# A change to a kernel

A Trainium2 kernel in Tile for eight cores. Each change is traced through the code before it is run; then its result is given, and at the end why.

## The inputs

From the reference program:

~~~python
D_MODEL = 1024
BATCH = 1
SEQ = 512
DEPTH = 2
N_META = 16
EXPAND = 2
D_INNER = EXPAND * D_MODEL
N_A = DEPTH // 2
N_B = DEPTH - N_A
GLA_HEADS = 4
GLA_DK_TOTAL = D_INNER // 2
GLA_HEAD_K = GLA_DK_TOTAL // GLA_HEADS
GLA_HEAD_V = D_INNER // GLA_HEADS
GLA_GATE_RANK = 16
GLA_GATE_NORMALIZER = 16.0
GLA_CHUNK = 16
GLA_IN_COLS = 2 * GLA_DK_TOTAL + D_INNER + GLA_GATE_RANK + D_INNER
FOX_HEADS = 16
FOX_HEAD_DIM = D_INNER // FOX_HEADS
FOX_BLOCK = 128
FOX_IN_COLS = 2 * D_INNER
KV_COLS = 2 * D_INNER + FOX_HEADS
RMS_EPS = 1e-6
NEG_INF = -1e30
kernel_name = "gla_fox_yoco_meta_hybrid"
_drawn_inputs = setup_float32
def setup_float32(seed: int = 0) -> dict:
    key = jax.random.key(0)
    ks = jax.random.split(key, 16)
    f32 = jnp.float32
    nrm = lambda k, shape, scale: jax.random.normal(k, shape, f32) * scale
    return {
        "x": nrm(ks[0], (BATCH, SEQ, D_MODEL), 1.0),
        "meta_tokens": nrm(ks[1], (N_META, D_MODEL), 1.0),
        "norm_g": 1.0 + nrm(ks[2], (DEPTH, D_MODEL), 0.02),
        "gla_w_in": nrm(ks[3], (N_A, D_MODEL, GLA_IN_COLS), D_MODEL ** -0.5),
        "gla_w_gate_up": nrm(ks[4], (N_A, GLA_GATE_RANK, GLA_DK_TOTAL), GLA_GATE_RANK ** -0.5),
        "gla_b_gate": nrm(ks[5], (N_A, GLA_DK_TOTAL), 0.02),
        "gla_head_norm_g": 1.0 + nrm(ks[6], (N_A, GLA_HEAD_V), 0.02),
        "gla_w_out": nrm(ks[7], (N_A, D_INNER, D_MODEL), 0.5 * D_INNER ** -0.5),
        "kv_norm_g": 1.0 + nrm(ks[8], (D_MODEL,), 0.02),
        "fox_w_kv": nrm(ks[9], (D_MODEL, KV_COLS), D_MODEL ** -0.5),
        "fox_b_forget": nrm(ks[10], (FOX_HEADS,), 0.02),
        "fox_w_in": nrm(ks[11], (N_B, D_MODEL, FOX_IN_COLS), D_MODEL ** -0.5),
        "fox_w_out": nrm(ks[12], (N_B, D_INNER, D_MODEL), 0.5 * D_INNER ** -0.5),
        "final_norm_g": 1.0 + nrm(ks[13], (D_MODEL,), 0.02),
    }
def setup_float32(seed=0):
    import zlib
    import numpy as np
    out = dict(_drawn_inputs(seed))
    spreads = {}
    factors = {'norm_g': 4.274,
     'gla_b_gate': 8.0,
     'gla_head_norm_g': 8.0,
     'kv_norm_g': 8.0,
     'fox_b_forget': 8.0,
     'final_norm_g': 2.746}
    for name, (base, spread) in spreads.items():
        noise = np.random.default_rng([zlib.crc32(name.encode()), seed]).standard_normal(out[name].shape)
        drawn = base * np.exp(spread * noise) if base else spread * noise
        out[name] = __import__('jax').numpy.asarray(drawn.astype(out[name].dtype))
    for name, factor in factors.items():
        out[name] = (out[name] * factor).astype(out[name].dtype)
    return out
def setup_inputs():
    return {k: jnp.asarray(v).astype(jnp.bfloat16) for k, v in setup_float32(0).items()}
~~~

## The kernel

This version passes the check below. Parts that the changes do not touch are left out, as marked.

~~~python
# ... lines 1 to 3 stand in the diff
import concourse.tile as tile
from concourse import mybir
ACT = mybir.ActivationFunctionType
ALU = mybir.AluOpType
BF = mybir.dt.bfloat16
F16 = mybir.dt.float16
F32 = mybir.dt.float32
U16 = mybir.dt.uint16
L = 528
HALF = 264
N = 88
M = 11
# ... lines 16 to 26 left out
QI, QD, QL32, QL64 = 0, N, 2 * N, 2 * N + 32
KD, KL64, KL32 = 2 * N + 56, 3 * N + 56, 3 * N + 120
ETOT = 3 * N + 152
# ... lines 30 to 32 left out
    cum = (j <= i).astype(np.float64)
# ... lines 34 to 43 left out
    rem = np.zeros((128, N))
# ... lines 45 to 47 left out
    off, cols, o = {}, [], 0
# ... lines 49 to 73 left out
    t[0, N + np.arange(16), np.arange(16)] = 1.0
    t[1, :, N] = 1.0
    return t.reshape(256, N + 1).astype(np.float16)
def _own_table():
    t = np.zeros((8, 128, 2 * M))
    m = np.arange(M)
    for c in range(8):
# ... lines 81 to 86 stand in the diff
    V, S, T, G = nc.vector, nc.scalar, nc.tensor, nc.gpsimd
    S.preload_act_table_set("natural_log_exp_and_others")
    o16, c16 = _consts16()
    o32, c32 = _consts32()
    d16 = nc.inline_tensor(c16, name="c16")
    d32 = nc.inline_tensor(c32, name="c32")
# ... lines 93 to 99 stand in the diff
        PS = ctx.enter_context(tc.psum_pool(name="ps", bufs=1))
        def bank(shape, dt=F32):
            return PS.tile(shape, dt, tag="mm", name="mm", bufs=8)
        cid = nc.sync.partition_id()
        head = cid // 2
        half = cid % 2
        xin = ins["x"]
        def q_sync(dst, src):
            nc.sync.dma_start(out=dst, in_=src)
        def wload(dst, src):
            nc.sync.dma_start(out=dst, in_=src.rearrange("(k p) c -> p k c", p=128))
        xt = [P.tile([N + 16, 1024], BF, name="x0"), P.tile([N, 1024], BF, name="x1"), P.tile([N, 1024], BF, name="x2")]
        S.dma_start(out=xt[0][N:N + 16, :], in_=ins["meta_tokens"][:, :])
        q_sync(xt[0][16:N, :], xin[0, bass.ds(half * 264, 72), :])
        q_sync(xt[0][0:16, :], xin[0, bass.ds(half * 248, 16), :])
        gw = ins["gla_w_in"]
        wk = P.tile([128, 8, 256], BF, name="wk", tag="wk")
        wq = P.tile([128, 8, 256], BF, name="wq", tag="wq")
        wv = P.tile([128, 8, 512], BF, name="wv", tag="wv")
        wr = P.tile([128, 8, 512], BF, name="wr", tag="wr")
        wg = P.tile([128, 8, 16], BF, name="wg")
        rows1 = P.tile([16, 128], BF, name="rows1")
        rows = P.tile([20, 128], BF, name="rows")
        kbf = P.tile([128, 128 + N], BF, name="kbf")
        hsel = P.tile([128, N + 1], F16, name="hsel")
        k16 = P.tile([128, c16.shape[1]], F16, name="k16")
        wup = P.tile([17, 256], BF, name="wup")
        k32 = P.tile([128, c32.shape[1]], F32, name="k32")
        S.dma_start(out=rows1[:], in_=ins["norm_g"][:, :].flatten().rearrange("(k p) -> k p", p=128))
# ... lines 129 to 139 stand in the diff
        G.dma_start(out=rows[0:8, :], in_=ins["kv_norm_g"][:].rearrange("(k p) -> k p", p=128))
        G.dma_start(out=rows[8:16, :], in_=ins["final_norm_g"][:].rearrange("(k p) -> k p", p=128))
        G.dma_start(out=rows[16:20, :], in_=ins["gla_head_norm_g"][:, :].flatten().rearrange("(k p) -> k p", p=128))
        wload(wq[:], gw[0, :, bass.ds(head * 256, 256)])
        q_sync(k32[:], d32[:, :])
        wload(wr[:, 0:4], gw[0, 0:512, bass.ds(head * 512 + 4112, 512)])
        wload(wr[:, 4:8], gw[0, 512:1024, bass.ds(head * 512 + 4112, 512)])
        wo1 = P.tile([128, 4, 1024], BF, name="wo1")
        nc.sync.dma_start(out=wo1[:], in_=ins["gla_w_out"][0, :, :].rearrange("(k p) c -> p k c", p=128))
        xo = [P.tile([N + M, 1024], BF, name="xo0"), P.tile([2 * M, 1024], BF, name="xo1"), P.tile([2 * M, 1024], BF, name="xo2")]
        q_sync(xo[0][0:16, :], ins["meta_tokens"][:, :])
        q_sync(xo[0][16:N, :], xin[0, 0:72, :])
        q_sync(xo[0][N:N + M, :], xin[0, bass.ds(cid * M + 248, M), :])
# ... lines 153 to 158 left out
        w2k = P.tile([128, 8, 256], BF, name="w2k")
        w2v = P.tile([128, 8, 258], BF, name="w2v")
        w2q = P.tile([128, 8, 256], BF, name="w2q")
        w2r = P.tile([128, 8, 256], BF, name="w2r")
# ... lines 163 to 167 left out
        with nc.allow_non_contiguous_dma(reason="two forget columns"):
            wload(w2v[:, :, 256:258], kvw[:, bass.ds(cid * 2 + 4096, 2)])
        bf_row = P.tile([1, 2], BF, name="bf_row")
        q_sync(bf_row[:], ins["fox_b_forget"][:].rearrange("(o c) -> o c", o=1))
        wo2 = P.tile([128, 2, 1024], BF, name="wo2", tag="wk")
        nc.sync.dma_start(out=wo2[:], in_=ins["fox_w_out"][0, :, :].rearrange("(k p) c -> p k c", p=128))
        def c16v(name, n=None, m=None):
            o, w = o16[name]
            return k16[0:(n or 128), o:o + (m or w)]
        def c32v(name):
            o, w = o32[name]
            return k32[0:N, o:o + w]
        id16 = c16v("id")
        idb = kbf[:, 0:128]
# ... lines 182 to 205 stand in the diff
        ktl = []
        gtl = []
        for b in range(3):
            t = P.tile([128, 2, 5, N], BF, name="ktd%d" % b)
            G.memset(t[:], 0.0)
            ktl.append(t)
            t = P.tile([17, N], F16, name="gtx%d" % b)
            V.memset(t[:], 1.0)
            gtl.append(t)
        KT = P.tile([128, 2, L], F16, name="KT")
        QT = P.tile([128, 2, L], F16, name="QT")
        SR = P.tile([128, 2, L], F16, name="SR")
        XH = P.tile([128, 8, L], F16, name="XH", tag="wv")
        V2 = [P.tile([N, 256], F16, name="V2_%d" % t) for t in range(6)]
        FL = [P.tile([N, 2], F32, name="FL%d" % t) for t in range(6)]
        CB = P.tile([128, 2, L], F32, name="CB", tag="wq")
        h1 = [P.tile([128, 8, 2 * M], F32, name="h1_%d" % j) for j in range(3)]
        rs1 = P.tile([128, 8, 128], F16, name="rs1")
        rs2 = P.tile([128, 8, 128], F16, name="rs2")
        ra = [P.tile([N, 1024], F16, name="ra%d" % j) for j in range(3)]
        rb = [P.tile([128, 8, 8, 2, M], F16, name="rb%d" % j) for j in range(3)]
        rc = [P.tile([N, 1024], F16, name="rc%d" % t) for t in range(6)]
        rd = [P.tile([128, 8, 8, M], BF, name="rd%d" % t) for t in range(6)]
        shared = [t[:] for t in [rs1, rs2] + ra + rb + rc + rd]
        cc = ctx.enter_context(
            tc.collective(replica_groups=[list(range(8))], shared_outs=shared, sems=20))
        def send(dst, src, sem, **kw):
            n = cc.remote_dma_broadcast_einops(dst, src, remote_sem=cc.sems[sem], **kw)
            cc.wait_inc(cc.sems[sem], n, acquire=[dst])
# ... lines 235 to 392 stand in the diff
                if s == 1:
                    terms.append((kt[:, :, 4, :], ql32[:]))
                if s == 2:
                    terms.append((kt[:, :, 3, :], ql64[:]))
                cnt = 0
                for lt, rt in terms:
# ... lines 399 to 419 stand in the diff
                T.matmul(op[:, c, :], d["vs"][:, c * 128:(c + 1) * 128], d["at"][:], start=True, stop=False)
                if b:
                    for i in range(2):
# ... lines 423 to 645 stand in the diff
~~~

## The check

Each version is built for the chip and then run in the instruction-level simulator with its race detector on. The run must end, and the outputs must be finite and agree with the reference within bounds. A version can fail by a data race, a semaphore race, a deadlock, NaN or inf, wrong values, a read of memory that it has not written, or a refusal by the build. The simulator fills memory that was never written with NaN and refuses most reads of bytes that still belong to an earlier tile. Tile gives a tile its slot at its first write; tiles of one tag take their slots in the order in which the code first writes them, while other ready work may be reordered; a deadlock over slots is found when the kernel is built.

## Change 1, to the kernel above

~~~diff
--- before.py
+++ after.py
@@ -1,3 +1,4 @@
+from contextlib import ExitStack
 import numpy as np
 import ml_dtypes
 import concourse.bass as bass
@@ -81,6 +82,60 @@
         t[c, c * M + m, m] = 1.0
         t[c, N + m, M + m] = 1.0
     return t.reshape(1024, 2 * M).astype(ml_dtypes.bfloat16)
+class Plan:
+    HOP = 0.2
+    def __init__(self, arrivals, resources):
+        self.free = {}
+        self.time = dict(arrivals)
+        self.res = {k: [0.0] * n for k, n in resources.items()}
+        self.chains = []
+    def add(self, gen, prio):
+        self.chains.append([prio, gen, 0.0, None, next(gen)])
+    def start(self, chain):
+        eng, dur, deps, acq, rel, sig = chain[4]
+        t = chain[2] + (self.HOP if chain[3] not in (None, eng) else 0.03)
+        t = max(t, self.free.get(eng, 0.0))
+        for d in deps:
+            if d not in self.time:
+                return None
+            t = max(t, self.time[d] + self.HOP)
+        need = {}
+        for a in acq:
+            need[a] = need.get(a, 0) + 1
+        for a, n in need.items():
+            if len(self.res[a]) < n:
+                return None
+            t = max(t, sorted(self.res[a])[n - 1] + self.HOP)
+        return t
+    def run(self):
+        while self.chains:
+            cand = [(self.start(c), i) for i, c in enumerate(self.chains)]
+            cand = [(t, i) for t, i in cand if t is not None]
+            assert cand, [c[4] for c in self.chains]
+            first = min(cand)[0]
+            t, i = min(((t, i) for t, i in cand if t <= first + 0.25), key=lambda x: (self.chains[x[1]][0], x[0]))
+            c = self.chains[i]
+            eng, dur, deps, acq, rel, sig = c[4]
+            end = t + dur
+            self.free[eng] = end
+            for a in acq:
+                self.res[a].sort()
+                self.res[a].pop(0)
+            for a in rel:
+                a, _, lag = a.partition("@")
+                self.res[a].append(end + float(lag or 0))
+            for a in sig:
+                a, _, lag = a.partition("@")
+                self.time[a] = end + float(lag or 0)
+            c[2], c[3] = end, eng
+            try:
+                c[4] = next(c[1])
+            except StopIteration:
+                self.chains.pop(i)
+def step(eng, dur, deps="", acq="", rel="", sig=""):
+    return eng, dur, deps.split(), acq.split(), rel.split(), sig.split()
+def pe(cols):
+    return cols / 2000.0
 def kernel(tc, ins, outs):
     nc = tc.nc
     out = outs[0]
@@ -93,7 +148,6 @@
     dbf = nc.inline_tensor(_constsbf(), name="cbf")
     dhalf = nc.inline_tensor(_half_table(), name="chalf")
     down = nc.inline_tensor(_own_table(), name="cown")
-    from contextlib import ExitStack
     with ExitStack() as ctx:
         P = ctx.enter_context(tc.sbuf_pool(name="persist", bufs=1))
         W = ctx.enter_context(tc.sbuf_pool(name="work", bufs=2))
@@ -129,11 +183,11 @@
         G.dma_start(out=kbf[:], in_=dbf[:, :])
         q_sync(hsel[:], dhalf[bass.ds(half * 128, 128), :])
         G.dma_start(out=wg[:], in_=gw[0, :, 4096:4112].rearrange("(k p) c -> p k c", p=128))
-        wload(wk[:], gw[0, :, bass.ds(head * 256 + 1024, 256)])
         G.dma_start(out=wup[0:16, :], in_=ins["gla_w_gate_up"][0, :, :])
         G.dma_start(out=wup[16:17, :], in_=ins["gla_b_gate"][:, :])
         q_sync(xt[1][:], xin[0, bass.ds(half * 264 + 72, N), :])
         q_sync(k16[:], d16[:, :])
+        wload(wk[:], gw[0, :, bass.ds(head * 256 + 1024, 256)])
         wload(wv[:, 0:4], gw[0, 0:512, bass.ds(head * 512 + 2048, 512)])
         wload(wv[:, 4:8], gw[0, 512:1024, bass.ds(head * 512 + 2048, 512)])
         q_sync(xt[2][:], xin[0, bass.ds(half * 264 + 160, N), :])
@@ -182,24 +236,19 @@
         negm = kbf[:, 128:128 + N]
         ones_bf = P.tile([128, 128], BF, name="ones_bf")
         V.memset(ones_bf[:], 1.0)
+        warm = P.tile([128, 512], BF, name="warm")
+        V.memset(warm[:], 1.0)
         ones_row = P.tile([1, 128], BF, name="ones_row")
         V.memset(ones_row[:], 1.0)
         epsc = P.tile([128, 1], F32, name="epsc")
         V.memset(epsc[:], EPS)
-        warm = P.tile([128, 512], BF, name="warm")
-        G.memset(warm[:], 1.0)
         wps = bank([128, 512])
-        for i in range(12):
+        for i in range(8):
             T.matmul(wps[:], ones_bf[:], warm[:], start=True, stop=True)
         gains = P.tile([128, 36], F32, name="gains")
         gps = bank([128, 16], BF)
         T.transpose(gps[:], rows1[:], idb[0:16, 0:16])
         V.tensor_copy(gains[:, 0:16], gps[:])
-        def more_gains():
-            gps2 = bank([128, 20], BF)
-            T.transpose(gps2[:], rows[:], idb[0:20, 0:20])
-            V.tensor_copy(gains[:, 16:36], gps2[:])
-            V.tensor_scalar_mul(ghead[:], gains[:, 32:36], 1.0 / 64.0)
         ghead = P.tile([128, 4], F32, name="ghead")
         sflag = P.tile([128, 1], F32, name="sflag")
         V.tensor_copy(sflag[:], hsel[:, N:N + 1])
@@ -235,158 +284,217 @@
         def rstd_from(dst, src, n, inv):
             S.activation(dst, src, ACT.Ln, bias=epsc[0:n, :], scale=inv)
             S.activation(dst, dst, ACT.Exp, bias=0.0, scale=-0.5)
-        def silu(dst, rp, shape, eng):
+        def silu(dst, rp, shape, eng, width, sig):
+            yield step("DVE", 0.07 + width * 1.04e-3, acq="sil", rel="ps")
             rcl = W.tile([128] + shape, F16, name="sil_r")
             V.tensor_scalar_max(rcl[:], rp, -80.0)
+            w = 0.1 + width * 0.83e-3
+            yield step("ACT", w)
             e = W.tile([128] + shape, F32, name="sil_e")
             S.activation(e[:], rcl[:], ACT.Exp, scale=-1.0)
+            yield step("ACT", w)
             S.activation(e[:], e[:], ACT.Ln, bias=1.0)
+            yield step("ACT", w)
             sg = W.tile([128] + shape, F16, name="sil_s")
             S.activation(sg[:], e[:], ACT.Exp, scale=-1.0)
+            if eng is V:
+                yield step("DVE", 0.07 + width * 0.55e-3, rel="sil", sig=sig)
+            else:
+                yield step("POOL", 0.1 + width * 2e-3, rel="sil", sig=sig)
             eng.tensor_mul(dst, rcl[:], sg[:])
-        def logsig(dst, src, shape, tag):
-            ab = W.tile(shape, F32, name=tag)
-            S.activation(ab[:], src, ACT.Abs)
-            S.activation(ab[:], ab[:], ACT.Exp, scale=-1.0)
-            S.activation(ab[:], ab[:], ACT.Ln, bias=1.0)
-            V.scalar_tensor_tensor(dst, src, 0.0, ab[:], op0=ALU.min, op1=ALU.subtract)
         B = [dict() for _ in range(3)]
+        def more_gains():
+            yield step("PE", 0.03, "rows", acq="ps")
+            gps2 = bank([128, 20], BF)
+            T.transpose(gps2[:], rows[:], idb[0:20, 0:20])
+            yield step("DVE", 0.18, rel="ps", sig="gains")
+            V.tensor_copy(gains[:, 16:36], gps2[:])
+            V.tensor_scalar_mul(ghead[:], gains[:, 32:36], 1.0 / 64.0)
         def prep(b):
             d = B[b]
             rows_n = N + 16 if b == 0 else N
+            if b == 0:
+                yield step("ACT", 1.04, "x0")
+            else:
+                yield step("DVE", 1.14, "x%d" % b)
             junk = W.tile([N + 16, 1024], BF, name="junk", tag="z")
-            rs = W.tile([N + 16, 1], F32, name="rs")
+            rs = P.tile([N + 16, 1], F32, name="xrs%d" % b)
             if b == 0:
                 S.activation(junk[0:rows_n, :], xt[b][:], ACT.Square, accum_out=rs[0:rows_n, :])
             else:
                 V.tensor_tensor_reduce(out=junk[0:rows_n, :], in0=xt[b][:], in1=xt[b][:], op0=ALU.mult, op1=ALU.add, scale=1.0, scalar=0.0, accum_out=rs[0:rows_n, :])
+            yield step("ACT", 0.45)
             rstd_from(rs[0:rows_n, :], rs[0:rows_n, :], rows_n, 1.0 / 1024.0)
-            dg = W.tile([N + 16, N], F16, name="dg")
+            yield step("DVE", 0.15, "hsel k16")
+            dg = P.tile([N + 16, N], F16, name="dg%d" % b)
             pick = hsel[0:rows_n, 0:N] if b == 0 else id16[0:N, 0:N]
             V.tensor_scalar_mul(dg[0:rows_n, :], pick, rs[0:rows_n, :])
             xn = P.tile([128, 8, N], F16, name="xn%d" % b)
+            d["xn"] = xn
+            yield step("PE", pe(704), acq="ps ps")
+            tps = []
             for a in range(2):
                 tp = bank([128, 4, N])
+                tps.append(tp)
                 for k in range(4):
                     c = a * 4 + k
                     T.matmul(tp[:, k, :], xt[b][:, c * 128:(c + 1) * 128], dg[0:rows_n, :], start=True, stop=True)
-                V.tensor_mul(xn[:, a * 4:a * 4 + 4, :], tp[:], gains[:, a * 4:a * 4 + 4].unsqueeze(2).broadcast_to([128, 4, N]))
-            d["xn"] = xn
+            for a in range(2):
+                yield step("DVE", 0.43, rel="ps", sig="xn%d" % b if a else "")
+                V.tensor_mul(xn[:, a * 4:a * 4 + 4, :], tps[a][:], gains[:, a * 4:a * 4 + 4].unsqueeze(2).broadcast_to([128, 4, N]))
+        def gate(b):
+            d = B[b]
+            yield step("PE", pe(704), "xn%d wg" % b, acq="ps")
+            xn = d["xn"]
             gp = bank([16, N])
             for k in range(8):
                 T.matmul(gp[:], wg[:, k, :], xn[:, k, :], start=k == 0, stop=k == 7)
+            yield step("ACT", 0.13, rel="ps")
             gt = gtl[b]
             S.copy(gt[0:16, :], gp[:])
+            yield step("PE", pe(256), "wup", acq="ps")
             lg = bank([N, 256])
             T.matmul(lg[:], gt[:], wup[:], start=True, stop=True)
+            yield step("ACT", 0.27)
+            ab = P.tile([N, 256], F32, name="ab%d" % b)
+            S.activation(ab[:], lg[:], ACT.Abs)
+            yield step("ACT", 0.33)
+            S.activation(ab[:], ab[:], ACT.Exp, scale=-1.0)
+            yield step("ACT", 0.33)
+            S.activation(ab[:], ab[:], ACT.Ln, bias=1.0)
+            yield step("DVE", 0.34, rel="ps", sig="la%d" % b)
             la = P.tile([N, 256], F16, name="la%d" % b)
-            logsig(la[:], lg[:], [N, 256], "ab")
+            V.scalar_tensor_tensor(la[:], lg[:], 0.0, ab[:], op0=ALU.min, op1=ALU.subtract)
             d["la"] = la
         def kk(b):
             d = B[b]
-            xn = d["xn"]
+            yield step("PE", pe(16 * N), "xn%d wk" % b, acq="ps")
             kp = bank([128, 2, N])
             for c in range(2):
                 for k in range(8):
-                    T.matmul(kp[:, c, :], wk[:, k, c * 128:(c + 1) * 128], xn[:, k, :], start=k == 0, stop=k == 7)
+                    T.matmul(kp[:, c, :], wk[:, k, c * 128:(c + 1) * 128], d["xn"][:, k, :], start=k == 0, stop=k == 7)
+            yield step("ACT", 0.2, rel="ps", sig="ks%d" % b)
             ks = P.tile([128, 2, N], F16, name="ks%d" % b)
             S.copy(ks[:], kp[:])
             d["ks"] = ks
         def vv(b):
             d = B[b]
-            xn = d["xn"]
+            yield step("PE", pe(2048), "xn%d wv0" % b, acq="ps")
             vp = bank([N, 512])
-            for k in range(8):
-                T.matmul(vp[:], xn[:, k, :], wv[:, k, :], start=k == 0, stop=k == 7)
+            for k in range(4):
+                T.matmul(vp[:], d["xn"][:, k, :], wv[:, k, :], start=k == 0, stop=False)
+            yield step("PE", pe(2048), "wv1")
+            for k in range(4, 8):
+                T.matmul(vp[:], d["xn"][:, k, :], wv[:, k, :], start=False, stop=k == 7)
+            yield step("ACT", 0.48, rel="ps", sig="vs%d" % b)
             vs = P.tile([N, 512], F16, name="vs%d" % b)
             S.activation(vs[:], vp[:], ACT.Copy, scale=1.0 / 16.0)
             d["vs"] = vs
         def rem(b):
             d = B[b]
+            yield step("PE", pe(256 + 128 + 50), "la%d ks%d k16" % (b, b), acq="ps ps ps")
             la, ks = d["la"], d["ks"]
             er = bank([N, 256])
             T.matmul(er[:], c16v("trem", N), la[:], start=True, stop=True)
-            ers = W.tile([N, 256], F32, name="ers")
-            S.activation(ers[:], er[:], ACT.Exp)
             ktp = bank([N, 256], F16)
             for i in range(2):
                 T.transpose(ktp[:, i * 128:(i + 1) * 128], ks[:, i, :], id16)
-            kr = P.tile([N, 256], F16, name="kr%d" % b)
-            V.tensor_mul(kr[:], ktp[:], ers[:])
-            d["kr"] = kr
             dps = bank([128, 2])
             oe = o16["te"][0] + QI + N - 1
             for i in range(2):
                 T.matmul(dps[:, i:i + 1], la[:, i * 128:(i + 1) * 128], k16[0:N, oe:oe + 1], start=True, stop=True)
+            yield step("ACT", 0.27, acq="ers", rel="ps")
+            ers = W.tile([N, 256], F32, name="ers")
+            S.activation(ers[:], er[:], ACT.Exp)
+            yield step("DVE", 0.34, rel="ps ers", sig="kr%d" % b)
+            kr = P.tile([N, 256], F16, name="kr%d" % b)
+            V.tensor_mul(kr[:], ktp[:], ers[:])
+            d["kr"] = kr
+            yield step("ACT", 0.05, rel="ps", sig="dec%d" % b)
             dec = P.tile([128, 2], F32, name="dec%d" % b)
             S.activation(dec[:], dps[:], ACT.Exp)
             d["dec"] = dec
         def state(b):
             d = B[b]
-            st = P.tile([128, 2, 512], F16, name="st%d" % b)
+            yield step("PE", pe(1024), "kr%d vs%d" % (b, b), acq="ps ps")
+            sps = []
             for i in range(2):
                 sp = bank([128, 512])
                 T.matmul(sp[:], d["kr"][:, i * 128:(i + 1) * 128], d["vs"][:], start=True, stop=True)
+                sps.append(sp)
+            st = P.tile([128, 2, 512], F16, name="st%d" % b)
+            d["st"] = st
+            for i in range(2):
+                sig = "st%d" % b if i else ""
                 if b:
-                    V.scalar_tensor_tensor(st[:, i, :], B[b - 1]["st"][:, i, :], d["dec"][:, i:i + 1], sp[:], op0=ALU.mult, op1=ALU.add)
+                    yield step("DVE", 0.66, "st%d dec%d" % (b - 1, b), rel="ps", sig=sig)
+                    V.scalar_tensor_tensor(st[:, i, :], B[b - 1]["st"][:, i, :], d["dec"][:, i:i + 1], sps[i][:], op0=ALU.mult, op1=ALU.add)
                 elif i:
-                    S.copy(st[:, i, :], sp[:])
+                    yield step("ACT", 0.48, rel="ps", sig=sig)
+                    S.copy(st[:, i, :], sps[i][:])
                 else:
-                    V.tensor_copy(st[:, i, :], sp[:])
-            d["st"] = st
+                    yield step("DVE", 0.6, rel="ps", sig=sig)
+                    V.tensor_copy(st[:, i, :], sps[i][:])
         def handoff():
+            yield step("POOL", 0.1, "st2", sig="rs1@1.6")
             send(rs1[:], B[2]["st"][:].rearrange("p i (r f) -> p (i r) f", f=128), 0, rearrange="R p S f -> S p R f")
+            yield step("POOL", 1.1, "rs1")
             s2 = P.tile([128, 4, 2, 128], F16, name="s2")
             ev = rs1[:].rearrange("p (h s) f -> p h s f", s=2)[:, :, 0, :]
             G.tensor_copy(s2[:, :, 0, :], ev)
             G.tensor_copy(s2[:, :, 1, :], ev)
+            yield step("POOL", 0.1, sig="rs2@1.6")
             send(rs2[:], s2[:].rearrange("p h s f -> p (h s) f"), 1, rearrange="R p S f -> S p R f")
-            for b in range(1, 3):
-                sc = P.tile([128, 2], F32, name="sc%d" % b)
-                prev = B[b - 1].get("sc")
-                if prev is None:
-                    V.tensor_scalar_mul(sc[:], B[0]["dec"][:], sflag[:])
-                else:
-                    V.tensor_mul(sc[:], prev[:], B[b - 1]["dec"][:])
-                B[b]["sc"] = sc
+        def carry(b):
+            yield step("DVE", 0.13, "dec%d" % (b - 1) + (" sc1" if b == 2 else ""), sig="sc%d" % b)
+            sc = P.tile([128, 2], F32, name="sc%d" % b)
+            if b == 1:
+                V.tensor_scalar_mul(sc[:], B[0]["dec"][:], sflag[:])
+            else:
+                V.tensor_mul(sc[:], B[1]["sc"][:], B[1]["dec"][:])
+            B[b]["sc"] = sc
         def qq(b):
             d = B[b]
-            xn, la, ks = d["xn"], d["la"], d["ks"]
+            yield step("PE", pe(16 * N), "xn%d wq" % b, acq="ps")
             qp = bank([128, 2, N])
             for c in range(2):
                 for k in range(8):
-                    T.matmul(qp[:, c, :], wq[:, k, c * 128:(c + 1) * 128], xn[:, k, :], start=k == 0, stop=k == 7)
-            q = W.tile([128, 2, N], F16, name="qs")
+                    T.matmul(qp[:, c, :], wq[:, k, c * 128:(c + 1) * 128], d["xn"][:, k, :], start=k == 0, stop=k == 7)
+            yield step("ACT", 0.2, rel="ps", sig="q%d" % b)
+            q = P.tile([128, 2, N], F16, name="qs%d" % b)
             S.copy(q[:], qp[:])
+            d["q"] = q
+        def ee(b):
+            d = B[b]
+            yield step("PE", pe(2 * ETOT), "la%d k16" % b, acq="ps ps es")
             es = W.tile([128, 2, ETOT], F32, name="es")
+            d["es"] = es
             oe = o16["te"][0]
+            eps_ = []
             for i in range(2):
-                ee = bank([128, ETOT])
-                T.matmul(ee[:], la[:, i * 128:(i + 1) * 128], k16[0:N, oe:oe + ETOT], start=True, stop=True)
-                S.activation(es[:, i, :], ee[:], ACT.Exp)
-            qi = P.tile([128, 2, N], F16, name="qi%d" % b)
-            qx = P.tile([128, 2, N], F16, name="qx%d" % b)
-            qd = W.tile([128, 2, N], BF, name="qd")
-            ql32 = W.tile([128, 2, 32], BF, name="ql32")
-            ql64 = W.tile([128, 2, 24], BF, name="ql64")
-            kt = ktl[b]
+                et = bank([128, ETOT])
+                T.matmul(et[:], d["la"][:, i * 128:(i + 1) * 128], k16[0:N, oe:oe + ETOT], start=True, stop=True)
+                eps_.append(et)
+            for i in range(2):
+                yield step("ACT", 0.42, rel="ps", sig="es%d" % b if i else "")
+                S.activation(es[:, i, :], eps_[i][:], ACT.Exp)
+        def aa(b):
+            d = B[b]
+            ends = [(0, 32), (32, 64), (64, N)]
+            yield step("DVE", 0.75, "q%d es%d ks%d" % (b, b, b))
+            q, ks, es, kt = d["q"], d["ks"], d["es"], ktl[b]
+            qd = P.tile([128, 2, N], BF, name="qd%d" % b)
+            ql32 = P.tile([128, 2, 32], BF, name="ql32_%d" % b)
+            ql64 = P.tile([128, 2, 24], BF, name="ql64_%d" % b)
             V.tensor_mul(qd[:], q[:], es[:, :, QD:QD + N])
+            for s, (a, e) in enumerate(ends):
+                V.tensor_mul(kt[:, :, s, a:e], ks[:, :, a:e], es[:, :, KD + a:KD + e])
+            yield step("DVE", 0.6)
             V.tensor_mul(ql64[:], q[:, :, 64:N], es[:, :, QL64:QL64 + 24])
             V.tensor_mul(ql32[:], q[:, :, 32:64], es[:, :, QL32:QL32 + 32])
-            ends = [(0, 32), (32, 64), (64, N)]
-            for s, (a, e) in enumerate(ends):
-                V.tensor_mul(kt[:, :, s, a:e], ks[:, :, a:e], es[:, :, KD + a:KD + e])
             V.tensor_mul(kt[:, :, 3, 0:64], ks[:, :, 0:64], es[:, :, KL64:KL64 + 64])
             V.tensor_mul(kt[:, :, 4, 0:32], ks[:, :, 0:32], es[:, :, KL32:KL32 + 32])
-            V.tensor_mul(qi[:], q[:], es[:, :, QI:QI + N])
-            d["qi"], d["qx"] = qi, qx
-            for i in range(2):
-                V.tensor_scalar_mul(qx[:, i, :], qi[:, i, :], d["sc"][:, i:i + 1] if b else sflag[:])
-            d["qd"], d["ql32"], d["ql64"] = qd, ql32, ql64
-        def aa(b):
-            d = B[b]
-            kt, qd, ql32, ql64 = ktl[b], d["qd"], d["ql32"], d["ql64"]
-            ends = [(0, 32), (32, 64), (64, N)]
+            yield step("PE", 0.28, acq="ps")
             ap = bank([N, N])
             for s, (a, e) in enumerate(ends):
                 terms = [(kt[:, :, s, :], qd[:, :, a:e])]
@@ -399,21 +507,32 @@
                     for i in range(2):
                         cnt += 1
                         T.matmul(ap[:, a:e], lt[:, i, :], rt[:, i, :], start=cnt == 1, stop=cnt == 2 * len(terms))
+            yield step("DVE", 0.16, "k32", rel="ps", sig="at%d" % b)
             at = P.tile([N, N], F16, name="at%d" % b)
             V.tensor_mul(at[:], ap[:], c32v("tril"))
             d["at"] = at
+            yield step("DVE", 0.55, "sc%d" % b if b else "", rel="es", sig="qi%d" % b)
+            qi = P.tile([128, 2, N], F16, name="qi%d" % b)
+            qx = P.tile([128, 2, N], F16, name="qx%d" % b)
+            V.tensor_mul(qi[:], q[:], es[:, :, QI:QI + N])
+            for i in range(2):
+                V.tensor_scalar_mul(qx[:, i, :], qi[:, i, :], d["sc"][:, i:i + 1] if b else sflag[:])
+            d["qi"], d["qx"] = qi, qx
         def rr(b):
             d = B[b]
-            xn = d["xn"]
+            yield step("PE", pe(16 * N), "xn%d wr0 wr1" % b, acq="ps")
             rp = bank([128, 4, N])
             for c in range(4):
+                if c == 2:
+                    yield step("PE", pe(16 * N))
                 for k in range(8):
-                    T.matmul(rp[:, c, :], wr[:, k, c * 128:(c + 1) * 128], xn[:, k, :], start=k == 0, stop=k == 7)
+                    T.matmul(rp[:, c, :], wr[:, k, c * 128:(c + 1) * 128], d["xn"][:, k, :], start=k == 0, stop=k == 7)
             sr = P.tile([128, 4, N], F16, name="sr%d" % b)
-            silu(sr[:], rp[:], [4, N], V)
             d["sr"] = sr
+            yield from silu(sr[:], rp[:], [4, N], V, 4 * N, "sr%d" % b)
         def oy(b):
             d = B[b]
+            yield step("PE", pe(4 * N * (3 if b else 1)), "vs%d at%d qi%d" % (b, b, b) + (" st%d" % (b - 1) if b else "") + " rs2", acq="ps")
             s0 = rs2[:].rearrange("p (i r) f -> p i r f", i=2)
             op = bank([128, 4, N])
             for c in range(4):
@@ -423,223 +542,255 @@
                         T.matmul(op[:, c, :], B[b - 1]["st"][:, i, c * 128:(c + 1) * 128], d["qi"][:, i, :], start=False, stop=False)
                 for i in range(2):
                     T.matmul(op[:, c, :], s0[:, i, c, :], d["qx"][:, i, :], start=False, stop=i == 1)
+            yield step("ACT", 0.36)
             sq = W.tile([128, 4, N], BF, name="sq")
             S.activation(sq[:], op[:], ACT.Square)
+            yield step("DVE", 0.88, "sr%d gains" % b, rel="ps")
             u = W.tile([128, 4, N], F16, name="u")
             for c in range(4):
                 V.scalar_tensor_tensor(u[:, c, :], op[:, c, :], ghead[:, c:c + 1], d["sr"][:, c, :], op0=ALU.mult, op1=ALU.mult)
+            yield step("PE", 0.1, acq="ps")
             ssp = bank([N, 1])
             for c in range(4):
                 T.matmul(ssp[:], sq[:, c, :], ones_bf[:, 0:1], start=c == 0, stop=c == 3)
+            yield step("PE", pe(2048), "wo1", acq="ps")
+            ys = []
+            def ymm(hf):
+                y = bank([N, 512])
+                for c in range(4):
+                    T.matmul(y[:], u[:, c, :], wo1[:, c, hf * 512:(hf + 1) * 512], start=c == 0, stop=c == 3)
+                ys.append(y)
+            ymm(0)
+            yield step("ACT", 0.3, rel="ps")
             rs = W.tile([N, 1], F32, name="ors")
             rstd_from(rs[:], ssp[:], N, 1.0 / 512.0)
+            yield step("DVE", 0.07)
             V.tensor_scalar_mul(rs[:], rs[:], 64.0)
+            yield step("PE", pe(2048), acq="ps ya")
+            ymm(1)
             ya = W.tile([N, 1024], F16, name="ya", tag="ya")
-            for hf in range(2):
-                hs = slice(hf * 512, (hf + 1) * 512)
-                y = bank([N, 512])
-                for c in range(4):
-                    T.matmul(y[:], u[:, c, :], wo1[:, c, hs], start=c == 0, stop=c == 3)
-                if hf == 0:
-                    S.activation(ya[:, hs], y[:], ACT.Copy, scale=rs[:])
-                else:
-                    V.tensor_scalar_mul(ya[:, hs], y[:], rs[:])
+            yield step("ACT", 0.57, rel="ps")
+            S.activation(ya[:, 0:512], ys[0][:], ACT.Copy, scale=rs[:])
+            yield step("DVE", 0.66, rel="ps")
+            V.tensor_scalar_mul(ya[:, 512:1024], ys[1][:], rs[:])
+            yield step("POOL", 0.1, rel="ya@1.5", sig="ra%d@1.5" % b)
             send(ra[b][:], ya[:], 2 + b, rearrange="R (S t) f -> S (R t) f", sizes={"t": M})
-        def bcast_rstd(h, m):
-            sq = W.tile([128, 8, 2 * M], BF, name="hsq")
+        def rms_steps(h, m, out):
+            yield step("ACT", 0.2, rel="")
+            sq = W.tile([128, 8, 2 * M], BF, name="hsq", bufs=4)
             S.activation(sq[:, :, 0:m], h, ACT.Square)
+            yield step("PE", 0.2, acq="ps")
             sp = bank([128, m])
             for k in range(8):
                 T.matmul(sp[:], ones_bf[:], sq[:, k, 0:m], start=k == 0, stop=k == 7)
-            r = W.tile([128, 2 * M], F32, name="hr")
-            rstd_from(r[:, 0:m], sp[:], 128, 1.0 / 1024.0)
-            return r
+            yield step("ACT", 0.35, rel="ps")
+            rstd_from(out, sp[:], 128, 1.0 / 1024.0)
         def owner1(j):
             m = 2 * M
+            yield step("PE", 0.42, "ra%d xo" % j, acq="ps")
             hp = bank([128, 8, m])
             xsel = osel[0:N + M, :] if j == 0 else idb[0:m, 0:m]
             for k in range(8):
                 ks = slice(k * 128, (k + 1) * 128)
                 T.matmul(hp[:, k, :], xo[j][:, ks], xsel, start=True, stop=False)
                 T.matmul(hp[:, k, :], ra[j][:, ks], c16v("sel1", N), start=False, stop=True)
+            yield step("DVE", 0.25)
             V.tensor_copy(h1[j][:], hp[:])
-            r = bcast_rstd(hp[:], m)
-            xb = W.tile([128, 8, m], F16, name="xb")
+            r = P.tile([128, m], F32, name="hr%d" % j)
+            yield from rms_steps(hp[:], m, r[:])
+            yield step("DVE", 0.25, rel="ps")
+            xb = P.tile([128, 8, m], F16, name="xb%d" % j)
             V.tensor_mul(xb[:], h1[j][:], r[:].unsqueeze(1).broadcast_to([128, 8, m]))
+            yield step("POOL", 0.1, sig="rb%d@2.0" % j)
             send(rb[j][:].rearrange("p r k h t -> p r k (h t)"), xb[:], 5 + j, repeat="R p k t -> S p R k t")
         w2s = {}
-        def fold_gains():
-            for nm, w, g0 in (("k", w2k, 16), ("q", w2q, 8), ("r", w2r, 8), ("v", w2v, 16)):
-                t = w[:].bitcast(F16)
-                for k in range(8):
-                    V.tensor_scalar_mul(t[:, k, :], w[:, k, :], gains[:, g0 + k:g0 + k + 1])
-                w2s[nm] = t
+        def fold(nm, w, g0):
+            t = w[:].bitcast(F16)
+            w2s[nm] = t
+            for k in range(8):
+                yield step("DVE", 0.2, "gains w2" + nm, sig="f" + nm if k == 7 else "")
+                V.tensor_scalar_mul(t[:, k, :], w[:, k, :], gains[:, g0 + k:g0 + k + 1])
         def both(t, j):
             return t.rearrange("p c (h n) -> p c h n", h=2)[:, :, :, j * N:(j + 1) * N]
-        def proj(j):
+        def relay(j):
             dst = both(XH[:], j).rearrange("p k h (r t) -> p k h r t", t=M)
             for h in range(2):
+                yield step("DVE", 0.25, "rb%d" % j, sig="xh%d" % j if h else "")
                 V.tensor_copy(dst[:, :, h], rb[j][:, :, :, h, :].rearrange("p r k t -> p k r t"))
+        def proj(nm, j):
             x = both(XH[:], j)
-            ps = {}
-            for nm in ("k", "q", "r"):
-                pp = bank([128, 2, 2, N])
-                for c in range(2):
-                    for k in range(8):
-                        T.matmul(pp[:, c], w2s[nm][:, k, c * 128:(c + 1) * 128], x[:, k], start=k == 0, stop=k == 7)
-                if nm == "k":
-                    V.tensor_copy(both(KT[:], j), pp[:])
-                elif nm == "q":
-                    S.activation(both(QT[:], j), pp[:], ACT.Copy, scale=128.0 ** -0.5)
-                else:
-                    silu(both(SR[:], j), pp[:], [2, 2, N], G)
-            for h in range(2):
-                t = 3 * h + j
-                vf = bank([N, 258])
+            yield step("PE", pe(16 * 2 * N / 2), "xh%d f%s" % (j, nm), acq="ps")
+            pp = bank([128, 2, 2, N])
+            for c in range(2):
+                if c:
+                    yield step("PE", pe(16 * 2 * N / 2))
                 for k in range(8):
-                    T.matmul(vf[:], XH[:, k, t * N:(t + 1) * N], w2s["v"][:, k, :], start=k == 0, stop=False)
-                T.matmul(vf[:, 256:258], ones_row[:, 0:N], bf_row[:], start=False, stop=True)
-                logsig(FL[t][:], vf[:, 256:258], [N, 2], "fa")
-                S.copy(V2[t][:], vf[:, 0:256])
-        PP = {}
-        def scores(t):
+                    T.matmul(pp[:, c], w2s[nm][:, k, c * 128:(c + 1) * 128], x[:, k], start=k == 0, stop=k == 7)
+            if nm == "k":
+                yield step("DVE", 0.43, rel="ps", sig="K%d" % j)
+                V.tensor_copy(both(KT[:], j), pp[:])
+            elif nm == "q":
+                yield step("ACT", 0.36, rel="ps", sig="Q%d" % j)
+                S.activation(both(QT[:], j), pp[:], ACT.Copy, scale=128.0 ** -0.5)
+            else:
+                yield from silu(both(SR[:], j), pp[:], [2, 2, N], G, 4 * N, "SR%d" % j)
+        def vproj(t):
+            yield step("PE", pe(2100), "xh%d fv" % (t % 3), acq="ps")
+            vf = bank([N, 258])
+            for k in range(8):
+                T.matmul(vf[:], XH[:, k, t * N:(t + 1) * N], w2s["v"][:, k, :], start=k == 0, stop=False)
+            T.matmul(vf[:, 256:258], ones_row[:, 0:N], bf_row[:], start=False, stop=True)
+            yield step("ACT", 0.06)
+            ab = P.tile([N, 2], F32, name="fa%d" % t)
+            S.activation(ab[:], vf[:, 256:258], ACT.Abs)
+            yield step("ACT", 0.28, sig="V%d" % t)
+            S.copy(V2[t][:], vf[:, 0:256])
+            yield step("ACT", 0.25)
+            S.activation(ab[:], ab[:], ACT.Exp, scale=-1.0)
+            S.activation(ab[:], ab[:], ACT.Ln, bias=1.0)
+            yield step("DVE", 0.07, rel="ps", sig="FL%d" % t)
+            V.scalar_tensor_tensor(FL[t][:], vf[:, 256:258], 0.0, ab[:], op0=ALU.min, op1=ALU.subtract)
+        def cum(t):
             t0 = t * N
             mk = t0 + N
+            yield step("PE", 0.4, "FL%d k32" % t + (" CB%d" % (t - 1) if t else ""), acq="ps")
             cp = bank([128, 2, N])
             for h in range(2):
                 T.matmul(cp[:, h, :], FL[t][:, h:h + 1].broadcast_to([N, 128]), c32v("tf"), start=True, stop=True)
+            yield step("ACT", 0.45, rel="ps", sig="CB%d" % t)
             for h in range(2):
                 if t:
                     S.activation(CB[:, h, t0:mk], cp[:, h, :], ACT.Identity, bias=CB[:, h, t0 - 1:t0])
                 else:
                     S.copy(CB[:, h, t0:mk], cp[:, h, :])
-            ps = []
-            segs = [(0, min(mk, 5 * N))] + ([(5 * N, mk)] if mk > 5 * N else [])
-            for h in range(2):
-                z = W.tile([N, L], F32, name="z", tag="z")
-                mx = W.tile([N, 2], F32, name="mx")
-                for i, (a, e) in enumerate(segs):
-                    sp = bank([N, e - a])
-                    has = e == mk
-                    T.matmul(sp[:], QT[:, h, t0:mk], KT[:, h, a:e], start=True, stop=not has)
-                    if has:
-                        T.matmul(sp[:, t0 - a:e - a], idb[0:N, 0:N], negm[0:N, :], start=False, stop=True)
-                    V.tensor_tensor_reduce(out=z[:, a:e], in0=sp[:], in1=CB[0:N, h, a:e], op0=ALU.add, op1=ALU.max, scale=1.0, scalar=-3e38, accum_out=mx[:, i:i + 1])
-                if len(segs) == 2:
-                    V.tensor_max(mx[:, 0:1], mx[:, 0:1], mx[:, 1:2])
-                V.tensor_scalar_mul(mx[:, 0:1], mx[:, 0:1], -1.0)
-                p = W.tile([N, L], F16, name="p", bufs=4)
-                sm = W.tile([N, 1], F32, name="sm", bufs=4)
-                S.activation(p[:, 0:mk], z[:, 0:mk], ACT.Exp, bias=mx[:, 0:1], accum_out=sm[:])
-                V.reciprocal(sm[:], sm[:])
-                V.tensor_scalar_mul(p[:, 0:mk], p[:, 0:mk], sm[:])
-                ps.append(p)
-            PP[t] = ps
-        def pv(t):
+        PP = {}
+        U = {}
+        def scores(t, h):
             t0 = t * N
             mk = t0 + N
-            ps = PP[t]
-            op = bank([128, 2, N])
-            for h in range(2):
-                pt = bank([N, 6, N], F16)
-                for j in range(t + 1):
-                    T.transpose(pt[:, j, :], ps[h][:, j * N:(j + 1) * N], id16[0:N, 0:N])
-                pts = W.tile([N, 6, N], F16, name="pts")
-                V.tensor_copy(pts[:, 0:t + 1, :], pt[:, 0:t + 1, :])
-                for j in range(t + 1):
-                    T.matmul(op[:, h, :], V2[j][:, h * 128:(h + 1) * 128], pts[:, j, :], start=j == 0, stop=j == t)
-            u = W.tile([128, 2, N], F16, name="u2")
-            V.tensor_mul(u[:], op[:], SR[:, :, t0:mk])
+            segs = [(0, min(mk, 5 * N))] + ([(5 * N, mk)] if mk > 5 * N else [])
+            need = " ".join("K%d" % j for j in range(min(t, 2) + 1)) + " Q%d" % (t % 3)
+            yield step("PE", pe(mk + N), need, acq=" ".join(["ps"] * len(segs)))
+            sps = []
+            for a, e in segs:
+                sp = bank([N, e - a])
+                has = e == mk
+                T.matmul(sp[:], QT[:, h, t0:mk], KT[:, h, a:e], start=True, stop=not has)
+                if has:
+                    T.matmul(sp[:, t0 - a:e - a], idb[0:N, 0:N], negm[0:N, :], start=False, stop=True)
+                sps.append(sp)
+            yield step("DVE", 0.2 + mk * 1.04e-3, "CB%d" % t, acq="z", rel=" ".join(["ps"] * len(segs)))
+            z = W.tile([N, L], F32, name="z", tag="z")
+            mx = W.tile([N, 2], F32, name="mx", bufs=4)
+            for i, (a, e) in enumerate(segs):
+                V.tensor_tensor_reduce(out=z[:, a:e], in0=sps[i][:], in1=CB[0:N, h, a:e], op0=ALU.add, op1=ALU.max, scale=1.0, scalar=-3e38, accum_out=mx[:, i:i + 1])
+            if len(segs) == 2:
+                V.tensor_max(mx[:, 0:1], mx[:, 0:1], mx[:, 1:2])
+            V.tensor_scalar_mul(mx[:, 0:1], mx[:, 0:1], -1.0)
+            yield step("ACT", 0.3 + mk * 0.83e-3, acq="p", rel="z")
+            p = W.tile([N, L], F16, name="p", bufs=4)
+            sm = W.tile([N, 1], F32, name="sm", bufs=4)
+            S.activation(p[:, 0:mk], z[:, 0:mk], ACT.Exp, bias=mx[:, 0:1], accum_out=sm[:])
+            yield step("DVE", 0.2 + mk * 0.27e-3, sig="p%d%d" % (t, h))
+            V.reciprocal(sm[:], sm[:])
+            V.tensor_scalar_mul(p[:, 0:mk], p[:, 0:mk], sm[:])
+            PP[t, h] = p
+        def pv(t, h):
+            t0 = t * N
+            mk = t0 + N
+            yield step("PE", pe(mk), "p%d%d " % (t, h) + " ".join("V%d" % i for i in range(t + 1)), acq="ps", rel="p@0.2")
+            p = PP[t, h]
+            pt = bank([N, 6, N], F16)
+            for j in range(t + 1):
+                T.transpose(pt[:, j, :], p[:, j * N:(j + 1) * N], id16[0:N, 0:N])
+            yield step("DVE", 0.07 + mk * 0.53e-3, acq="pts", rel="ps")
+            pts = W.tile([N, 6, N], F16, name="pts")
+            V.tensor_copy(pts[:, 0:t + 1, :], pt[:, 0:t + 1, :])
+            yield step("PE", pe(mk), acq="ps", rel="pts")
+            op = bank([128, N])
+            for j in range(t + 1):
+                T.matmul(op[:], V2[j][:, h * 128:(h + 1) * 128], pts[:, j, :], start=j == 0, stop=j == t)
+            yield step("DVE", 0.16, "SR%d" % (t % 3), acq="u2", rel="ps", sig="u%d%d" % (t, h))
+            u = W.tile([128, N], F16, name="u2", bufs=4)
+            V.tensor_mul(u[:], op[:], SR[:, h, t0:mk])
+            U[t, h] = u
+        def y2(t):
+            yield step("PE", pe(1024), "u%d0 u%d1 wo2" % (t, t), acq="ps ya")
             yb = W.tile([N, 1024], F16, name="yb", tag="ya")
             for hf in range(2):
                 hs = slice(hf * 512, (hf + 1) * 512)
+                if hf:
+                    yield step("PE", pe(1024), acq="ps", rel="u2 u2")
                 y = bank([N, 512])
                 for i in range(2):
-                    T.matmul(y[:], u[:, i, :], wo2[:, i, hs], start=i == 0, stop=i == 1)
-                (S.copy if hf == 0 else V.tensor_copy)(yb[:, hs], y[:])
+                    T.matmul(y[:], U[t, i][:], wo2[:, i, hs], start=i == 0, stop=i == 1)
+                if hf == 0:
+                    y0 = y
+            yield step("ACT", 0.48, rel="ps")
+            S.copy(yb[:, 0:512], y0[:])
+            yield step("DVE", 0.6, rel="ps")
+            V.tensor_copy(yb[:, 512:1024], y[:])
+            yield step("POOL", 0.1, rel="ya@1.5", sig="rc%d@1.5" % t)
             send(rc[t][:], yb[:], 8 + t, rearrange="R (S t) f -> S (R t) f", sizes={"t": M})
         def owner2(t):
             j, h = t % 3, t // 3
+            yield step("PE", 0.2, "rc%d" % t, acq="ps")
             hp = bank([128, 8, M])
             for k in range(8):
                 T.matmul(hp[:, k, :], rc[t][:, k * 128:(k + 1) * 128], c16v("sel2", N), start=True, stop=True)
-            h2 = W.tile([128, 8, M], F32, name="h2")
+            yield step("DVE", 0.16, rel="ps")
+            h2 = P.tile([128, 8, M], F32, name="h2_%d" % t)
             V.tensor_add(h2[:], hp[:], h1[j][:, :, h * M:(h + 1) * M])
-            r = bcast_rstd(h2[:], M)
+            r = P.tile([128, M], F32, name="hr2_%d" % t)
+            yield from rms_steps(h2[:], M, r[:])
+            yield step("DVE", 0.35)
             V.tensor_mul(h2[:], h2[:], gains[:, 24:32].unsqueeze(2).broadcast_to([128, 8, M]))
-            xf = W.tile([128, 8, M], BF, name="xf")
-            V.tensor_mul(xf[:], h2[:], r[:, 0:M].unsqueeze(1).broadcast_to([128, 8, M]))
+            xf = P.tile([128, 8, M], BF, name="xf%d" % t)
+            V.tensor_mul(xf[:], h2[:], r[:].unsqueeze(1).broadcast_to([128, 8, M]))
+            yield step("POOL", 0.1, sig="rd%d@1.5" % t)
             send(rd[t][:], xf[:], 14 + t, repeat="R p k t -> S p R k t")
         def final(t):
+            yield step("DVE", 0.25, "rd%d" % t, acq="fin")
             xl = W.tile([128, 8, N], BF, name="xl")
             V.tensor_copy(xl[:].rearrange("p k (r t) -> p k r t", r=8), rd[t][:].rearrange("p r k t -> p k r t"))
+            yield step("PE", pe(1024), acq="ps")
             tp = bank([N, 1024], BF)
             for k in range(8):
                 T.transpose(tp[:, k * 128:(k + 1) * 128], xl[:, k, :], idb)
+            yield step("ACT", 0.48)
             ob = W.tile([N, 1024], BF, name="ob")
             S.copy(ob[:, 0:512], tp[:, 0:512])
+            yield step("DVE", 0.33, rel="ps")
             V.tensor_copy(ob[:, 512:1024], tp[:, 512:1024])
+            yield step("SP", 0.6, rel="fin@2.5")
             if t == 0:
                 nc.sync.dma_start(out=out[0, 0:72, :], in_=ob[16:N, :])
             else:
                 nc.sync.dma_start(out=out[0, t * N - 16:t * N + N - 16, :], in_=ob[:])
-        prep(0)
-        kk(0)
-        prep(1)
-        kk(1)
-        vv(0)
-        prep(2)
-        rem(0)
-        kk(2)
-        more_gains()
-        rem(1)
-        state(0)
-        vv(1)
-        rem(2)
-        state(1)
-        vv(2)
-        state(2)
-        handoff()
-        qq(0)
-        rr(0)
-        aa(0)
-        qq(1)
-        rr(1)
-        aa(1)
-        oy(0)
-        qq(2)
-        rr(2)
-        aa(2)
-        oy(1)
-        owner1(0)
-        oy(2)
-        owner1(1)
-        fold_gains()
-        proj(0)
-        owner1(2)
-        scores(0)
-        proj(1)
-        pv(0)
-        scores(1)
-        proj(2)
-        owner2(0)
-        pv(1)
-        scores(2)
-        scores(3)
-        pv(2)
-        owner2(1)
-        final(0)
-        scores(4)
-        pv(3)
-        owner2(2)
-        final(1)
-        scores(5)
-        pv(4)
-        owner2(3)
-        final(2)
-        pv(5)
-        owner2(4)
-        final(3)
-        owner2(5)
-        final(4)
-        final(5)
+        plan = Plan(
+            dict(x0=2.9, hsel=3.2, wg=4.0, x1=4.5, k16=5.1, wk=6.7, wup=6.0, wv0=8.3, wv1=9.9, x2=10.4, rows=10.4,
+                 wq=12.0, k32=12.3, wr0=13.9, wr1=15.5, wo1=18.7, xo=20.6, w2k=22.6, w2q=24.2, w2r=25.8, w2v=27.8,
+                 wo2=29.4),
+            dict(ps=8, es=2, ers=2, sil=2, ya=2, z=2, p=4, pts=2, u2=4, fin=2))
+        chains = []
+        for b in range(3):
+            chains += [prep(b), gate(b), kk(b), vv(b), rem(b), state(b)]
+        chains.append(handoff())
+        chains.append(more_gains())
+        chains += [carry(1), carry(2)]
+        for b in range(3):
+            chains += [oy(b), owner1(b), qq(b), ee(b), aa(b), rr(b)]
+        chains += [relay(j) for j in range(3)]
+        for nm, w, g0 in (("k", w2k, 16), ("q", w2q, 8), ("v", w2v, 16), ("r", w2r, 8)):
+            chains.append(fold(nm, w, g0))
+        for j in range(3):
+            chains += [proj("k", j), proj("q", j)]
+        for t in range(6):
+            chains += [cum(t), final(t), owner2(t), scores(t, 0), scores(t, 1), pv(t, 0), pv(t, 1), y2(t)]
+            chains += [vproj(t)]
+            if t < 3:
+                chains += [proj("r", t)]
+        for i, c in enumerate(chains):
+            plan.add(c, i)
+        with tc.manual_schedule():
+            plan.run()
~~~

### Trace

1. The hunks in order.
 - `ExitStack` moves to the module top.
 - A `Plan` class with `step` and `pe` is added. It is plain Python and runs at build time.
 - The DMA of `wk` moves below `k16` on the sync queue.
 - `warm` moves from G.memset to V.memset, and the warm-up loop goes from 12 to 8 trips.
 - `more_gains` becomes a generator.
 - Every stage (`prep` to `final`) becomes a generator. Many W tiles become P tiles (`xrs`, `dg`, `ab`, `fa`, `qs`, `qd`, `ql32_`, `ql64_`, `xb`, `hr`, `hr2_`, `h2_`, `xf`). `hsq` and `mx` get bufs=4, and `u2` becomes one [128,N] tile per head with bufs=4.
 - The fixed call list becomes `plan.add` for each chain, then `plan.run()` under `tc.manual_schedule()`.

2. `ExitStack`, `warm`, the `wk` move. The DVE writes all of `warm` and `ones_bf` before the first `T.matmul(wps...`. `wps` is never read. The DMA of `wk` still stands before any `kk` body. These close.

3. When does a body run relative to its step? `add` calls `next(gen)`, which runs only the code before the first yield. For `fold` that is the bitcast and `w2s[nm] = t`, for `proj` it is `x = both(XH[:], j)`, for `scores` the segments. None emits an instruction. In `run`, `c[4] = next(c[1])` emits the body of the chosen step. `self.time[a] = ...` is set in that same trip, so a dependent body can only be emitted afterwards. `w2s` is filled for all names before any `proj` body. This closes.

4. Is each read emitted after its write? `gate(b)` waits on "xn%d", signalled with the second gain multiply. `rem` waits on la and ks, `state` on kr and vs, and on st(b-1) and dec(b) when b>0. `carry(1)` waits on dec0, `carry(2)` on dec1 and sc1, and the last `aa` step on sc(b). `oy(b)` waits on vs, at, qi, st(b-1), rs2, then sr and gains.
 `scores(0)` needs K0 Q0; `scores(1)` K0 K1 Q1, reading KT[0:176]; `scores(5)` K0..K2 and Q2, reading KT[0:528]. `both` writes both halves at once, so columns 264 to 527 are covered by K0..K2. `pv(5)` waits on V0..V5. `cum(t)` waits on CB(t-1), which writes the bias column t0-1. No read is emitted before its writer, and Tile puts semaphores on the edges.

5. PSUM slots, tag "mm", bufs=8. `prep` takes two and returns two. `rem` takes three (`er`, `ktp`, `dps`) and returns one after each of the Exp, the kr multiply and the dec Exp. `state` 2/2; `ee` 2/2; `owner1` hp is returned at the xb step after ACT's Square, and sp inside `rms_steps`; `oy` takes op, ssp, y0, y1 and returns four. `scores(5)` has segments (0,440) and (440,528), taking and returning two. `silu` returns rp with the only read of it. A release is booked no earlier than the trip that emits the last reader, so a ninth live bank is never emitted. Sizes: `ee` 416*4 = 1664 B, `pp` 352*4 = 1408 B, `vf` 1032 B, `pt` 6*88*2 = 1056 B, all under 2048.

6. Accumulation. `vv` splits k=0..3 and 4..7 with start only at k==0; `rr` and `proj` yield between column groups. The PSUM page of the Trainium skill says `first_mm` clears written-bits over the whole bank, on the quadrants the matmul writes. Does another group enter such a bank? Each group holds its own one-bank tile, and inside a tile one group ends before the next starts. The cleared bits belong to finished columns, whose data stay. Closed.

7. W slots counted by the plan: es, ers, sil, ya, z, p, pts, u2, fin. `junk` shares tag "z" with bufs=2, but its only accessor is its own write, so it is free at once. `sm` and `mx` go no further than `p` and `z`. `xl` and `ob` live under "fin".

8. W tags that the plan does not count: `sq`, `u` and `ors` in `oy`, two slots each, with three `oy` chains. Could the third `sq` be emitted before `ssp` of b=0? By the plan's times, if all three `oy` are ready near rs2: the op of b=0 ends 0.18 later, its Square starts 0.2 after, then DVE 0.88, then ssp. The op matmuls of b=1 and b=2 are 0.53 each, so Square of b=2 could come about 0.5 ahead of ssp of b=0. It then needs aa(2) finished by then, while aa(2) is of low rank and es has two slots. Whether the emission does this cannot be settled without running the whole plan.

9. If it does, is there a cycle? ACT would hold at Square of b=2 until ssp of b=0 has read `sq`. That ssp on PE needs Square of b=0 and earlier PE work; the DVE step `u` of b=0 needs op and sr0. None needs the held ACT instruction. With per-engine order the wait ends if neither the bank of that ssp nor any PE work ahead of it needs ACT work behind the held Square. For `u`, the reader is `ymm(1)`, which reads `u` and `wo1` and not `rs`, so it does not need the held DVE multiply either, unless its bank does. An allocator following one order over all engines would stop here; the printed lines do not show that.

10. Tags reused across phases: `XH` on wv, `CB` on wq and `wo2` on wk. `relay` and `cum` follow `vv` and `qq` through their data. `wo2`'s DMA stands outside the manual block, ahead of the `kk` readers in the text, and waits for their release; the PE does not need wo2 before `y2`. SP's later work is only the output DMAs, after `y2`.

11. Can the assertion in `run` fire? Scores hold banks while waiting for CB, which needs `vproj` and `cum` banks. With K2 and Q2 in, scores(2..4) hold six at most, `vproj(2)` a seventh, and `cum` outranks later scores for the one it returns. `u2` holds four and `y2` returns two. No exhaustion shows.

12. Values: the arithmetic is unchanged; `u2` per head multiplies `SR[:, h, t0:mk]`, and `y2` contracts both heads. GpSimd touches no PSUM: `proj` r gives it `rcl` and `sg`. SBUF growth is a few KiB.

13. Forecast: the riskiest new access is the third `sq`/`u` tile in `oy`, whose slot waits on PE reads that need nothing behind it. A slot deadlock at the build is the remaining danger; otherwise the version should pass.

Verdict before the run: it passes the check (chance of passing: 62 in 100).

### Result

The version passed the check.

## Why change 1 passed

A near version deadlocked:

~~~text
concourse.bass_interp.DeadlockException: Deadlock detected!
Tile rs1_257 (needed by I-258, InstCustomDveAnt from kernel.py::325) is waiting for a slot of tag 'rs1' (without tag= or offset=, a tile's tag is its name) of pool 'persist' (bufs=1); all of that tag's slots are held by rs1_226.
Tile wo2_168 (needed by I-169, InstDMACopy from kernel.py::227) is waiting for a slot of tag 'wk' of pool 'persist' (bufs=1); all of that tag's slots are held by wk_112.
If the tiles on a line above must be live at the same time, raise bufs= for their tag or give some of them another tag.
[cut]
~~~

From that version to this one:

~~~diff
--- before.py
+++ after.py
@@ -319,5 +319,5 @@
                 yield step("DVE", 1.14, "x%d" % b)
             junk = W.tile([N + 16, 1024], BF, name="junk", tag="z")
-            rs = P.tile([N + 16, 1], F32, name="rs%d" % b)
+            rs = P.tile([N + 16, 1], F32, name="xrs%d" % b)
             if b == 0:
                 S.activation(junk[0:rows_n, :], xt[b][:], ACT.Square, accum_out=rs[0:rows_n, :])
~~~

The change turns many two-slot `W` tiles into per-block tiles of the pool `persist`, whose tags have one slot and where a tile without `tag=` takes its name as tag. The easiest place to break is therefore a new name that equals an old one. `prep` is where it came closest: it now writes `rs = P.tile([N + 16, 1], F32, name="xrs%d" % b)`, giving xrs0, xrs1 and xrs2. The collective already owns `rs1 = P.tile([128, 8, 128], F16, name="rs1")` and `rs2`, which are in the `shared` list.

The near version wrote `name="rs%d" % b` there. For b=1 that is tag `rs1`, the tag of the handoff buffer. Its message says so: tile rs1_257 waits for a slot of tag `rs1` of `persist` (bufs=1), held by rs1_226. The shared buffer is still to be received into by `send(rs1[:], ...)` and read by the `s2` copies, and those need `st2`, which comes through the `state` chain from block 1's `prep`. So the slot is not freed before the waiting tile needs it. The wait of `wo2` on tag `wk` in the same message likely follows, since `kk(1)` reads `wk` and needs `xn1`. The prefix `xrs` removes the shared tag; the other lines do not differ.

On a chip. No chip run of this version is shown, and a pass in the simulator leaves that open.

The trace in hindsight. The forecast was right, but it did not rest on the place that mattered. Step 1 lists `xrs` among the new names, and no later step compares the new `P` names with those of the one-slot tags already in the pool; step 10 looks only at explicit tags.

Step 8 leaves open whether the third `sq` is emitted before `ssp` of block 0, and steps 9 and 13 keep a slot deadlock as a danger. The passing build settles that no such deadlock occurs in this schedule. Step 8's list of work tags that the plan does not count is also short by one: it omits `hsq`, which has four slots for the nine calls of `rms_steps`.

Step 10 is wrong that `cum` follows `qq` through its data. `cum(0)` writes `CB` on the tag of `wq` and waits on FL0, and that chain leads back through `xh0`, `rb0`, `ra0` and `qi0` to `qq(0)` alone. Nothing in the plan's dependencies puts `qq(1)` and `qq(2)`, which also read `wq`, before it; only the ranks and estimated times do. For `relay` and `vv` the claim holds, because `oy(0)` waits on rs2 and so on `st2` and `vs2`.

Step 11 rests partly on a guess: "No exhaustion shows" comes from a partial count, which leaves out the four banks that the two `scores(5, h)` chains can take once K2 and Q2 are in. The pass settles that the assertion `assert cand` did not fire.

To carry over. When a change moves tiles into a pool with `bufs=1` under formatted names, expand each name for every index and compare it with the names already used as tags there, above all long-lived shared buffers.
